# A change to a kernel

A Trainium2 kernel in raw Bass. Each change is traced through the code before it is run; then its result is given, and at the end why.

## The inputs

From the reference program:

~~~python
D_MODEL = 1024
BATCH = 1
SEQ = 256
DEPTH = 1
GDN_HEADS = 4
GDN_DK = 128
GDN_DV = 128
ML_HEADS = 4
ML_DK = 128
ML_DV = 128
CONV_WIDTH = 4
CHUNK = 64
GATE_SOFTCAP = 15.0
N_EXPERTS = 32
TOP_K = 4
D_EXPERT = 1024
SWIGLU_LIMIT = 7.0
SWIGLU_ALPHA = 1.702
EXPERT_BLOCK = 256
NORM_EPS = 1e-6
GDN_QK = GDN_HEADS * GDN_DK
GDN_V = GDN_HEADS * GDN_DV
ML_QK = ML_HEADS * ML_DK
ML_V = ML_HEADS * ML_DV
IN_WIDTHS = (GDN_QK, GDN_QK, GDN_V, GDN_V, GDN_HEADS, GDN_HEADS,
             ML_QK, ML_QK, ML_V, ML_V, ML_HEADS, ML_HEADS,
             D_MODEL, D_MODEL)
D_IN = sum(IN_WIDTHS)
SPLIT_POINTS = [int(s) for s in np.cumsum(IN_WIDTHS)[:-1]]
kernel_name = "hybrid_gdn_mlstm_moe_block"
~~~

The reference program's inputs, by name, type and shape:

~~~text
x: float32 [1, 256, 1024]
norm_mix: float32 [1, 1024]
w_in: float32 [1, 1024, 6160]
gdn_conv: float32 [1, 4, 1536]
gdn_a_log: float32 [1, 4]
gdn_dt_bias: float32 [1, 4]
gdn_norm: float32 [1, 128]
ml_conv: float32 [1, 4, 1024]
ml_b_i: float32 [1, 4]
ml_b_f: float32 [1, 4]
ml_norm: float32 [1, 512]
w_up_gdn: float32 [1, 512, 1024]
w_up_ml: float32 [1, 512, 1024]
w_out: float32 [1, 1024, 1024]
norm_ffn: float32 [1, 1024]
w_router: float32 [1, 1024, 32]
b_router: float32 [1, 32]
w_gate_up: float32 [1, 32, 1024, 2048]
b_gate_up: float32 [1, 32, 2048]
w_down: float32 [1, 32, 1024, 1024]
b_down: float32 [1, 32, 1024]
norm_final: float32 [1024]
~~~

## The kernel

This version passes the check below. Parts that the changes do not touch are left out, as marked.

~~~python
from contextlib import ExitStack
import concourse.bass as bass
from concourse import mybir
F32 = mybir.dt.float32
I32 = mybir.dt.int32
U32 = mybir.dt.uint32
BF16 = mybir.dt.bfloat16
ALU = mybir.AluOpType
ACT = mybir.ActivationFunctionType
AX = mybir.AxisListType
P = 128
GATE_SOFTCAP = 15.0
SWIGLU_LIMIT = 7.0
SWIGLU_ALPHA = 1.702
TOP_K = 4
NORM_EPS = 1e-6
HALF = 512
SLOTS = 64
# ... lines 19 to 22 left out
TAPS = 4
def decoder_layer(nc, x, norm_mix, w_in, gdn_conv, gdn_a_log, gdn_dt_bias, gdn_norm, ml_conv,
                  ml_b_i, ml_b_f, ml_norm, w_up_gdn, w_up_ml, w_out, norm_ffn, w_router,
                  b_router, w_gate_up, b_gate_up, w_down, b_down, norm_final, out):
    _, S, D = x.shape
    E = w_router.shape[2]
    FE = w_down.shape[2]
    H = gdn_a_log.shape[1]
    DH = gdn_norm.shape[1]
    T = S // P
    KC = D // P
    HC = H * DH // P
    assert DH == P and T == 2 and D == 1024 and FE == D and H == 4 and E == 32
    MORE = S // SLOTS - 1
    EXTRA = 16
    assert S * TOP_K // (SLOTS + 1) < EXTRA + 1
    FIXED = 4
    STAND_IN = E - FIXED - 1
    LONE, HEAVY, SECOND, LEFT = E - 2, E - 1, E, E + 1
# ... lines 42 to 44 left out
    N_GROUPS = len(GROUPS)
# ... lines 46 to 61 left out
    UP_FIRST = N_IN
    OUT_FIRST = UP_FIRST + 4
# ... lines 64 to 69 left out
        doubles.extend((DN, col, side) for side in range(2) for col in weights_of(g))
# ... lines 71 to 86 left out
    released.extend((DN, col, side) for side in range(2) for col in weights_of(N_GROUPS - 1))
# ... lines 88 to 92 left out
    with ExitStack() as ctx:
# ... lines 94 to 96 left out
        def sem(name):
            if name not in sems:
                sems[name] = ctx.enter_context(nc.semaphore(name))
            return sems[name]
# ... lines 101 to 111 left out
        xs = sb("xs", [P, T, D])
        hn = sb("hn", [P, T, D])
# ... lines 114 to 135 left out
        ident = sb("ident", [P, P])
        triu = mixer_only(P)
        striu = sb("striu", [P, P])
        ones = sb("ones", [P, P])
# ... lines 140 to 150 left out
        brt = sb("brt", [P, E])
        wr = sb("wr", [P, KC, E])
# ... lines 153 to 170 left out
        rstd = sb("rstd", [P, 2 * H])
        lg = sb("lg", [P, T, E])
        mx8 = sb("mx8", [P, T, 8])
        ix8 = sb("ix8", [P, T, 8], U32)
        ixf = sb("ixf", [P, T, 8])
        g4 = sb("g4", [P, T, TOP_K])
        gsum = sb("gsum", [P, T])
        eiota = sb("eiota", [P, E])
        siota = sb("siota", [P, SLOTS])
        chosen = sb("chosen", [P, T, E])
        gates = sb("gates", [P, T, E])
        dead_k = kd0[:, :, :].rearrange("p h i -> p (h i)")
# ... lines 183 to 185 left out
        XCOLS = LEFT + EXTRA
        posx = sb("posx", [P, T, XCOLS])
        gatex = sb("gatex", [P, T, XCOLS])
        expert_at = sb("expert_at", [P, XCOLS])
        pick = sb("pick", [3 * E, XCOLS])
        pickrow = sb("pickrow", [3 * E, 1])
        picked = sb("picked", [3 * E, 2, SLOTS], BF16)
# ... lines 193 to 201 left out
        ids = sb("ids", [1, XCOLS], I32)
        ecol = sb("ecol", [P, 1])
        rankT = cvm[0:E, 2 * HC - 2, :]
        eq = dead_k[:, S:S + T * TOP_K * E].rearrange("p (t j e) -> p t j e", t=T, j=TOP_K)
# ... lines 206 to 213 left out
        bank = [ctx.enter_context(nc.psum_tensor(f"bank{i}", [P, HALF], F32)) for i in range(4)]
        bank45 = ctx.enter_context(nc.psum_tensor("bank45", [P, 2, HALF], F32))
        bank67 = ctx.enter_context(nc.psum_tensor("bank67", [P, 2, HALF], F32))
        B = [b[:, :] for b in bank] + [bank45[:, 0, :], bank45[:, 1, :], bank67[:, 0, :], bank67[:, 1, :]]
        onehot = ltm[:, 0, :, :]
        weighted = ltm[:, 1, :, :]
        scat = ltm[:, 2, :, :]
        xT = cvg[:, 0:4, :].rearrange("p a (b s) -> p (a b) s", b=2)
        act = cvg[:, 4:8, :].rearrange("p (e a) s -> p e (a s)", e=2)
        actT = cvg[:, 8:12, :].rearrange("p (e a) s -> p e (a s)", e=2)
        glu_g = cvm[:, 0:2, :].rearrange("p a s -> p (a s)")
        glu_u = cvm[:, 2:4, :].rearrange("p a s -> p (a s)")
        glu_s = cvm[:, 4:6, :].rearrange("p a s -> p (a s)")
        scat_left = onehot
# ... lines 228 to 234 stand in the diff
        def double(d):
            return ring[:, ring_order[place_of[d] % DOUBLES], :]
        def full(place):
            if place < MIXER_PLACES:
                return f"w_full{2 * place}", MOE_FIRST // RING
            return f"ring_full{place}", 0
        def left_here(eng, place, n):
            name, before = full(place)
            eng.wait_ge(sem(name), n * 16 + 16 * (before + len([i for i in range(len(doubles)) if ring_order[i % DOUBLES] == place]) + 1))
# ... lines 244 to 248 left out
        def gate_up_done(eng, g, e):
            if g == SHARED and e == 0:
                eng.wait_ge(sem("shared_first_done"), 1)
            else:
                done_with(eng, (GU, LONE if g == N_GROUPS else weights_of(g)[min(e, len(weights_of(g)) - 1)], KC // 2 - 1))
# ... lines 254 to 268 left out
        def _(sp):
            for t in range(T):
                sp.dma_start(xs[:, t, :], x.rearrange("b (t p) d -> p (b t) d", p=P)[:, t, :]).then_inc(sem(f"x{t}_loaded"), 16)
            at = 0
            for src, name in ((gdn_conv, "l w (c p) -> (l w c) p"), (ml_conv, "l w (c p) -> (l w c) p"),
                              (norm_mix, "l (c p) -> (l c) p"), (norm_ffn, "l (c p) -> (l c) p")):
                v = src.rearrange(name, p=P)
                sp.dma_start(prm[at:at + v.shape[0], :], v).then_inc(sem("prm_loaded"), 16)
# ... lines 277 to 282 left out
            def fetch(i, e):
                kind, col, part = doubles[i]
# ... lines 285 to 288 left out
            for j in range(MOE_FIRST):
                if j >= RING:
                    sp.wait_ge(sem("piece_done"), j - RING + 1)
# ... lines 292 to 301 left out
            for i in range(1, DOUBLES):
                s = ring_order[i]
                if s == 5:
                    sp.wait_ge(sem("piece_done"), N_IN - 1)
                elif s == 8:
                    sp.wait_ge(sem("piece_done"), N_IN)
                elif s == 9:
                    sp.wait_ge(sem("piece_done"), MOE_FIRST)
                elif s in (6, 7):
                    sp.wait_ge(sem("og_ready"), T)
                else:
                    sp.wait_ge(sem("piece_done"), UP_FIRST + 2 * s + 2)
# ... lines 314 to 316 left out
            for i in range(DOUBLES, len(doubles)):
                col = doubles[i][1]
# ... lines 319 to 323 left out
                fetch(i, expert[col])
            left = left_count(sp)
            with sp.If(left > 0):
                with sp.Fori(0, left) as n:
                    one = sp.value_load(ids[0:1, bass.ds(LEFT + n, 1)], min_val=0, max_val=E - 1)
# ... lines 329 to 333 left out
            for t in range(T):
                sp.wait_ge(sem("result_ready"), t + 1)
                sp.dma_start(out.rearrange("b (t p) d -> p (b t) d", p=P)[:, t, :], hn[:, t, :]).then_inc(sem("stored"), 16)
            sp.wait_ge(sem("stored"), 16 * T)
        @block.gpsimd
        def _(pool):
            n = [0]
            def link(ins):
                n[0] += 1
                ins.then_inc(sem("pool_step"), 1)
                pool.wait_ge(sem("pool_step"), n[0])
            link(pool.memset(ident[:, :], 0.0))
            pool.affine_select(out=ident[:, :], in_=ident[:, :], compare_op=ALU.not_equal, fill=1.0, base=0,
                               pattern=[[-1, P]], channel_multiplier=1).then_inc(sem("ident_ready"), 1)
            link(pool.memset(ones[:, :], 1.0))
            pool.affine_select(out=triu[:, :], in_=ones[:, :], compare_op=ALU.is_ge, fill=0.0, base=0,
                               pattern=[[1, P]], channel_multiplier=-1).then_inc(sem("masks_ready"), 1)
            pool.affine_select(out=striu[:, :], in_=ones[:, :], compare_op=ALU.is_ge, fill=0.0, base=-1,
                               pattern=[[1, P]], channel_multiplier=-1).then_inc(sem("masks_ready"), 1)
            link(pool.memset(level[:, :, :], 0.0))
            for m, s in enumerate(LEVELS):
                v = level[:, m, :].rearrange("p (b h r) -> p b h r", h=2, r=s)[:, :, 1, :]
                link(pool.memset(v, -1.0))
                link(pool.affine_select(out=v, in_=v, compare_op=ALU.is_ge, fill=0.0, base=0,
                                        pattern=[[-2 * s, P // (2 * s)], [0, s]], channel_multiplier=1))
                pool.affine_select(out=v, in_=v, compare_op=ALU.is_ge, fill=0.0, base=s - 1,
                                   pattern=[[2 * s, P // (2 * s)], [0, s]],
# ... lines 361 to 367 stand in the diff
            link(pool.iota(expert_at[:, 0:FIXED], [[1, FIXED]], base=STAND_IN + 1, channel_multiplier=0,
                           allow_small_or_imprecise_dtypes=True))
            link(pool.iota(expert_at[:, FIXED:E], [[1, E - FIXED]], base=0, channel_multiplier=0,
                           allow_small_or_imprecise_dtypes=True))
            for i in range(3):
                ins = pool.iota(pickrow[i * E:(i + 1) * E, :], [[1, 1]], base=0, channel_multiplier=1,
                                allow_small_or_imprecise_dtypes=True)
                if i < 2:
                    link(ins)
            ins.then_inc(sem("tables_ready"), 1)
            pool.wait_ge(sem("expert_bias"), 48)
            for i in range(3):
                own = slice(i * E, (i + 1) * E)
# ... lines 381 to 386 left out
        TABLES = 4
        assert MOE_FIRST % RING == 0
        @block.tensor
        def _(pe):
            def proj(j):
                dst = B[6 + j % 2]
                landed(pe, j)
# ... lines 394 to 397 left out
                w = slot3(j % RING, KC)
                for c in range(2):
                    for k in range(KC):
# ... lines 401 to 404 left out
                        mm = pe.matmul(dst[:, c * S:(c + 1) * S], lhs, rhs, start=(k == 0), stop=(k == KC - 1))
                mm.then_inc(sem("piece_done"), 1)
# ... lines 407 to 425 left out
            def keep_busy(n, at=7):
                for i in range(n):
                    pe.matmul(B[at][:, 0:P], ident[:, :], ident[:, :], start=True, stop=True)
            keep_busy(12)
            pe.wait_ge(sem("prm_loaded"), 64)
            pe.transpose(B[4][:, 0:96], prm[:, :], ident[0:96, 0:96]).then_inc(sem("prm_turned"), 1)
# ... lines 432 to 449 left out
            pe.matmul(B[5][:, 64 + 2 * H:64 + 4 * H], triu[:, :], g8[:, 1, :], start=True, stop=False,
                      skip_group_check=True)
            pe.matmul(B[5][:, 64 + 3 * H:64 + 4 * H], ones[:, :], g8[:, 0, H:2 * H], start=False, stop=True,
                      skip_group_check=True)
            pe.matmul(B[5][:, 96:96 + H], ones[:, :], g8[:, 0, 0:H], start=True, stop=True,
                      skip_group_check=True).then_inc(sem("cum_done"), 1)
# ... lines 456 to 577 left out
            def lift(i):
# ... lines 579 to 582 left out
                if i >= 1:
                    pe.wait_ge(sem("lift_taken"), i)
# ... lines 585 to 590 left out
                mm.then_inc(sem("piece_done"), 1)
            def lift_chunk(i, t, banks):
                landed(pe, UP_FIRST + 2 + i)
                w = slot3((UP_FIRST + 2 + i) % RING, HC)
                for c in range(4):
                    for k in range(HC):
                        at = (c % 2) * S + t * P
                        mm = pe.matmul(B[banks[c // 2]][:, at:at + P], w[:, k, c * P:(c + 1) * P],
                                       cvg[:, 2 * HC + k, t * P:(t + 1) * P], start=(k == 0), stop=(k == HC - 1))
                if t == T - 1:
                    mm.then_inc(sem("piece_done"), 1)
# ... lines 602 to 615 left out
            pe.wait_ge(sem("lift_taken"), 2)
            lift_chunk(0, 0, (6, 7))
            pe.wait_ge(sem("og_ready"), T)
            transposes([og[:, 1, h * P:(h + 1) * P] for h in range(H)], (2,), "og_turned")
            pe.wait_ge(sem("ogT_ready"), T)
            lift_chunk(0, 1, (6, 7))
            lift_chunk(1, 1, (4, 5))
            def out_product(i, k, t, n):
                kk = 2 * i + k
# ... lines 625 to 664 stand in the diff
                    pe.wait_ge(sem("gu_taken"), n * 2 + e)
                pe.wait_ge(sem("picked_ready"), n * 2 + 2)
                for half in range(2):
                    for side in range(2):
                        at = side * FE + half * HALF
                        pe.matmul(B[4 + half][side * SLOTS:(side + 1) * SLOTS, :], picked[:, e, :], bgu[:, at:at + HALF],
                                  start=True, stop=False, skip_group_check=True)
            def gate_up_row(k, e, w, after=None):
                for half in range(2):
                    for side in range(2):
                        at = side * FE + half * HALF
                        mm = pe.matmul(B[4 + half][side * SLOTS:(side + 1) * SLOTS, :], xT[:, k, e * SLOTS:(e + 1) * SLOTS],
                                       w[:, (k % 2) * PIECE + at:(k % 2) * PIECE + at + HALF], start=False,
                                       stop=(k == KC - 1), skip_group_check=True)
                return mm
            def gate_up(n, e):
                col = LONE if n == N_GROUPS else weights_of(n)[min(e, len(weights_of(n)) - 1)]
# ... lines 682 to 688 left out
                for i in range(KC // 2):
                    if n == 0 and e == 0 and i % 2 == 0:
                        pe.wait_ge(sem("xT_ready"), i // 2 + 1)
                    d = (GU, col, i)
# ... lines 693 to 697 left out
                    elif i == KC // 2 - 1:
                        mm.then_inc(sem("shared_first_done"), 1)
            def down(n, sides=(0, 1)):
# ... lines 701 to 703 left out
                for side in sides:
# ... lines 705 to 707 left out
                    for j in range(4):
                        at = j * P + side * SLOTS
                        for half in range(2):
                            for e in range(2):
                                mm = pe.matmul(B[6 + half][e * SLOTS:(e + 1) * SLOTS, :], actT[:, e, at:at + SLOTS],
                                               by_block(double(of[e]), 4)[:, j, half * HALF:(half + 1) * HALF],
                                               start=(side == 0 and j == 0), stop=(side == 1 and j == 3),
                                               skip_group_check=True)
                                if j == 3 and half == 1 and (e == 1 or of[0] != of[1]):
                                    mm.then_inc(sem("double_done"), 1)
            def down_lone(side, w):
                for j in range(4):
                    at = j * P + side * SLOTS
                    for half in range(2):
                        mm = pe.matmul(B[4 + half][half * SLOTS:(half + 1) * SLOTS, :], actT_left[:, at:at + SLOTS],
                                       by_block(w, 4)[:, j, half * HALF:(half + 1) * HALF],
                                       start=(side == 0 and j == 0), stop=(side == 1 and j == 3),
                                       skip_group_check=True)
                return mm
            def turn_act(n, e, to):
                pe.wait_ge(sem("act_ready"), n * 2 + (e + 1))
                by_row = act[:, e, :].rearrange("s (p j) -> s j p", j=4)
                for c in range(4):
                    mm = pe.transpose(B[to][:, c * P:(c + 1) * P], by_row[:, c, :], ident[:, :])
                mm.then_inc(sem("act_turned"), 1)
            def turn_weighted(n, to):
                pe.wait_ge(sem("weighted_ready"), n * (2 * T) + 2 * T)
                for t in range(T):
                    mm = pe.transpose(B[to][:, t * P:(t + 1) * P], weighted[:, t, :], ident[:, :])
                mm.then_inc(sem("weighted_turned"), 1)
            def scatter(n):
                pe.wait_ge(sem("y_copied"), n * 2 + 2)
                pe.wait_ge(sem("scat_ready"), n + 1)
                for t in range(T):
                    for half in range(2):
                        mm = pe.matmul(B[2 * t + half], scat[:, t, :], ysb[:, half * HALF:(half + 1) * HALF],
                                       start=False, stop=False, skip_group_check=True)
                mm.then_inc(sem("scattered"), 1)
            def seed_sums():
                pe.wait_ge(sem("bdn_loaded"), 16)
                pe.wait_ge(sem("items_ready"), 1)
                pe.wait_ge(sem("turned_copied"), 2)
                for t in range(T):
# ... lines 751 to 769 stand in the diff
            for t in range(T):
                pe.transpose(B[1][0:E, t * P:(t + 1) * P], lg[:, t, :], ident[:, :])
            for t in range(T):
                mm = pe.matmul(B[0][0:E, S:S + 1], chosen[:, t, :], ones[:, 0:1], start=(t == 0), stop=(t == T - 1))
            for t in range(T):
                mm = pe.matmul(B[0][:, S + 32:S + 32 + E], ones[:, :], chosen[:, t, :], start=(t == 0), stop=(t == T - 1))
            mm.then_inc(sem("counts_done"), 1)
            gate_up(0, 0)
            pe.wait_ge(sem("again_ready"), 1)
            pe.matmul(B[0][0:E, S + 8:S + 8 + MORE], striu[0:E, 0:E], again[:, :], start=True, stop=True)
            pe.matmul(B[0][:, S + 16:S + 16 + MORE], ones[0:E, :], again[:, :], start=True, stop=True).then_inc(sem("order_done"), 1)
            pe.wait_ge(sem("onehot_ready"), 4 * T)
            gather(1, 1)
            gather(1, 0)
# ... lines 784 to 788 left out
            for t in range(T):
                pe.matmul(B[0][:, 64 + t * EXTRA:64 + (t + 1) * EXTRA], rankT[:, t * P:(t + 1) * P], placed[:, :],
                          start=True, stop=False)
                pe.matmul(B[0][:, 64 + t * EXTRA:64 + (t + 1) * EXTRA], ones[0:E, :], shift[:, :], start=False, stop=True)
# ... lines 793 to 798 left out
            for n in range(1, N_GROUPS):
# ... lines 800 to 808 left out
                pe.wait_ge(sem("onehot_ready"), n * (2 * T) + 4 * T)
# ... lines 810 to 844 left out
            with pe.If(left > 0):
                with pe.Fori(0, left) as n:
                    pe.wait_ge(sem("picked_ready"), n + ROUNDS * 2 + 1)
                    for k in range(KC):
                        for t in range(T):
                            by_row = hn[:, t, :].rearrange("s (i p j) -> s i j p", p=P, j=2)
# ... lines 851 to 856 left out
                    for half in range(2):
                        for side in range(2):
                            at = side * FE + half * HALF
# ... lines 860 to 867 left out
                    by_row = act[:, 0, :].rearrange("s (p j) -> s j p", j=4)
# ... lines 869 to 880 left out
        def _(dve):
            steps = [0]
            def link(ins):
                steps[0] += 1
                ins.then_inc(sem("dve_step"), 1)
                dve.wait_ge(sem("dve_step"), steps[0])
            def signal(ins, name):
                ins.then_inc(sem(name), 1)
            def bc(ap, shape):
                return ap.to_broadcast(shape)
            dve.memset(rstd[:, :], 1.0).then_inc(sem("root_warm"), 1)
            link(dve.memset(sbias[:, H:2 * H], 0.0))
            def mean_square(norm, t):
                dve.wait_ge(sem("x_squared"), norm * T + t + 1)
                dve.tensor_scalar(ss[:, t:t + 1], ss[:, t:t + 1], 1.0 / D, NORM_EPS, ALU.mult,
                                  ALU.add).then_inc(sem("mean_square_ready"), 1)
            def normalised(norm, t, done):
                dve.wait_ge(sem("root_ready"), norm * T + t + 1)
                link(dve.reciprocal(rstd[:, t:t + 1], rstd[:, t:t + 1]))
                dve.tensor_scalar(hn[:, t, :], xs[:, t, :], rstd[:, t:t + 1], None, ALU.mult).then_inc(sem(done), 1)
# ... lines 901 to 924 left out
            def conv(j):
                for c in range(2):
                    i = 2 * j + c
                    if i < 2 * HC:
                        dst, col, stride = cvg[:, i, :], i, 3 * HC
                    elif i < 4 * HC:
                        dst, col, stride = cvm[:, i - 2 * HC, :], 3 * HC * TAPS + i - 2 * HC, 2 * HC
                    else:
                        dst, col, stride = cvg[:, i - 2 * HC, :], i - 2 * HC, 3 * HC
# ... lines 934 to 986 left out
            dve.tensor_tensor(d8, d8, bc(triu[:, :].unsqueeze(1), [P, H * T, P]), ALU.mult).then_inc(sem("decay_ready"), 1)
# ... lines 988 to 1011 left out
            def mask_level(m):
                dve.tensor_tensor(m8, l8, bc(level[:, m, :].unsqueeze(1), [P, H * T, P]), ALU.mult).then_inc(sem("level_ready"), 1)
# ... lines 1014 to 1078 left out
            dve.tensor_tensor(kd0[:, :, :], B[0].rearrange("p (h i) -> p h i", h=H),
                              bc(ex8[:, 0:H].unsqueeze(2), [P, H, P]), ALU.mult).then_inc(sem("kd_ready"), 1)
# ... lines 1081 to 1102 left out
            dve.tensor_scalar(ss[:, :], ss[:, :], 1.0 / DH, NORM_EPS, ALU.mult, ALU.add).then_inc(sem("ml_ms_ready"), 1)
# ... lines 1104 to 1133 left out
            def gdn_rows(t):
                head_norm(og, scr, t, t * H)
                v = ss[:, t * H:(t + 1) * H]
                dve.tensor_scalar(v, v, 1.0 / DH, NORM_EPS, ALU.mult, ALU.add).then_inc(sem("gdn_ms_ready"), 1)
# ... lines 1138 to 1147 left out
            def merge_m(i):
                dve.wait_ge(sem("piece_done"), UP_FIRST + i + 1)
# ... lines 1150 to 1155 left out
                ins.then_inc(sem("lift_taken"), 1)
# ... lines 1157 to 1163 left out
            link(dve.tensor_tensor(og3, B[1].rearrange("p (h i) -> p h i", h=H),
                                   bc(ex8[:, H:2 * H].unsqueeze(2), [P, H, P]), ALU.mult))
# ... lines 1166 to 1170 left out
            link(dve.tensor_tensor(og[:, 1, :], og[:, 1, :], B[2], ALU.add))
            gdn_rows(1)
            take_ogT(1)
            dve.wait_ge(sem("lift_taken"), 2)
            for i in range(2):
                dve.wait_ge(sem("piece_done"), UP_FIRST + 2 + i + 1)
                for b in range(2):
                    at = slice(4 * i + 2 * b, 4 * i + 2 * b + 2)
                    v = gate_g[:, at, :].rearrange("p c s -> p (c s)")
                    link(dve.tensor_tensor(v, v, B[(6, 4)[i] + b], ALU.mult))
                    ins = dve.tensor_tensor(v, v, gate_m[:, at, :].rearrange("p c s -> p (c s)"), ALU.add)
                    if b == 0:
                        link(ins)
                ins.then_inc(sem("lift_taken"), 1)
            def residual(t, done, wait=None):
                for n in range(2):
                    if wait:
                        wait(2 * t + n)
                    v = xs[:, t, n * HALF:(n + 1) * HALF]
                    ins = dve.tensor_tensor(v, v, B[2 * t + n], ALU.add)
                    if n == 0:
                        link(ins)
                ins.then_inc(sem(done), 1)
            def out_bank(i):
                if i < 2 * T - 1:
                    dve.wait_ge(sem("out_bank_done"), i + 1)
                else:
                    dve.wait_ge(sem("piece_done"), MOE_FIRST)
            fw = lambda k, n, m: bc(prmT[:, 88 + k:88 + k + n].unsqueeze(2), [P, n, m])
            def take_x2T(t):
                for b in range(2 * t, 2 * t + 2):
                    dve.wait_ge(sem("x2_turned"), b + 1)
# ... lines 1203 to 1216 stand in the diff
                for t in range(T):
                    for e, col in enumerate(cols_of(n)):
                        dve.tensor_scalar(onehot[:, t, e * SLOTS:(e + 1) * SLOTS], siota[:, :], posx[:, t, col:col + 1], None,
                                          ALU.is_equal).then_inc(sem("onehot_ready"), 1)
            def make_weighted(n):
                for t in range(T):
                    for e, col in enumerate(cols_of(n)):
                        dve.tensor_scalar(weighted[:, t, e * SLOTS:(e + 1) * SLOTS], siota[:, :], posx[:, t, col:col + 1],
                                          gatex[:, t, col:col + 1], ALU.is_equal,
                                          ALU.mult).then_inc(sem("weighted_ready"), 1)
            def make_picked(n):
                for e, col in enumerate(cols_of(n)):
                    dve.tensor_copy(picked[:, e, :], bc(pick[:, col:col + 1], [3 * E, SLOTS])).then_inc(sem("picked_ready"), 1)
            def take_xT(n, b, count):
                dve.wait_ge(sem("gathered"), count)
                dve.tensor_tensor(xT[:, 4 * b:4 * b + 4, :], B[6 + b].rearrange("p (k s) -> p k s", k=4),
                                  bc(ffn_rows[:, 4 * b:4 * b + 4].unsqueeze(2), [P, 4, P]), ALU.mult).then_inc(sem("xT_ready"), 1)
            def glu(n, e):
# ... lines 1235 to 1245 left out
                dve.scalar_tensor_tensor(out=glu_u, in0=glu_u, scalar=1.0, in1=glu_g, op0=ALU.add,
# ... lines 1247 to 1253 left out
            def match_experts(first, end):
                return dve.tensor_scalar(pick[:, first:end], expert_at[0:3 * E, first:end], pickrow[:, :], None, ALU.is_equal)
            def swap_heavy(table, second_shift):
                v = table[:, :, 0:E]
                link(dve.tensor_tensor(moved[:, :, :], v, bc(at_heavy[:, :].unsqueeze(1), [P, T, E]), ALU.mult))
                link(dve.tensor_reduce(of_heavy[:, :], moved[:, :, :], AX.X, ALU.add))
                link(dve.tensor_copy(of_last[:, :], table[:, :, HEAVY]))
                link(dve.tensor_tensor(v, v, moved[:, :, :], ALU.subtract))
                for t in range(T):
                    ins = dve.scalar_tensor_tensor(out=table[:, t, 0:E], in0=at_heavy[:, :], scalar=of_last[:, t:t + 1],
                                                   in1=table[:, t, 0:E], op0=ALU.mult, op1=ALU.add)
                link(ins)
                dve.tensor_copy(table[:, :, HEAVY], of_heavy[:, :])
# ... lines 1267 to 1302 stand in the diff
            link(dve.tensor_tensor(g4[:, :, :], g4[:, :, :], bc(gsum[:, :].unsqueeze(2), [P, T, TOP_K]), ALU.mult))
            link(dve.tensor_tensor(eq, eq, bc(g4[:, :, :].unsqueeze(3), [P, T, TOP_K, E]), ALU.mult))
            dve.tensor_reduce(gates[:, :, :], eq.rearrange("p t j e -> p t e j"), AX.X, ALU.add).then_inc(sem("gates_ready"), 1)
            take_xT(0, 0, 1)
            take_xT(0, 1, 2)
            dve.wait_ge(sem("gates_ready"), 1)
            dve.tensor_copy(gatex[:, :, 0:FIXED], gates[:, :, E - FIXED:E])
            link(dve.tensor_copy(gatex[:, :, FIXED:E], gates[:, :, 0:E - FIXED]))
# ... lines 1311 to 1315 left out
            make_onehot(1)
            link(dve.memset(load8[:, E - FIXED:E], -1.0))
            link(dve.tensor_copy(load8[:, 0:E - FIXED], B[0][:, S + 32:S + 32 + E - FIXED]))
            link(dve.max(top8[:, :], load8[:, :]))
            link(dve.max_index(top8i[:, :], top8[:, :], load8[:, :]))
            link(dve.tensor_copy(heavy[:, :], top8i[:, 0:1]))
            dve.tensor_scalar(at_heavy[:, :], expert_at[:, 0:E], heavy[:, :], None, ALU.is_equal)
            link(dve.tensor_scalar(heavy_col[:, :], ecol[0:E, :], heavy[0:E, :], None, ALU.not_equal))
            for r in range(MORE):
                link(dve.tensor_scalar(again[:, r:r + 1], cntc[:, :], float((r + 1) * SLOTS), None, ALU.is_gt))
            dve.tensor_tensor(again[:, 0:1], again[:, 0:1], heavy_col[:, :], ALU.mult).then_inc(sem("again_ready"), 1)
            swap_heavy(posx, -float(SLOTS))
            swap_heavy(gatex, 0.0)
            dve.tensor_scalar(expert_at[:, SECOND:SECOND + 1], heavy[:, :], 0.0, None, ALU.add)
            link(dve.tensor_scalar(shift27[:, :], heavy[:, :], -1.0, float(STAND_IN), ALU.mult, ALU.add))
            link(dve.scalar_tensor_tensor(out=expert_at[:, 0:E], in0=at_heavy[:, :], scalar=shift27[:, :],
                                          in1=expert_at[:, 0:E], op0=ALU.mult, op1=ALU.add))
# ... lines 1333 to 1337 left out
            for r in range(MORE):
                for q in range(r):
                    link(dve.tensor_tensor(order[:, r:r + 1], order[:, r:r + 1], totals[0:E, q:q + 1], ALU.add))
            for r in range(MORE):
                link(dve.tensor_scalar(place[:, r, :], eiota[0:E, 0:EXTRA], order[:, r:r + 1], again[:, r:r + 1],
                                       ALU.is_equal, ALU.mult))
            link(dve.tensor_reduce(placed[:, :], place[:, :, :].rearrange("p r k -> p k r"), AX.X, ALU.add))
            link(dve.tensor_scalar(shift[:, :], place[:, 0, :], -float(SLOTS), None, ALU.mult))
            for r in range(1, MORE):
                ins = dve.scalar_tensor_tensor(out=shift[:, :], in0=place[:, r, :], scalar=-float((r + 1) * SLOTS),
                                               in1=shift[:, :], op0=ALU.mult, op1=ALU.add)
                if r < MORE - 1:
                    link(ins)
            ins.then_inc(sem("placed_ready"), 1)
            link(dve.tensor_reduce(cnt[:, 0:1], totals[:, :], AX.X, ALU.add))
            link(dve.tensor_copy(n_left[:, :], cnt[:, 0:1]))
            done_with(dve, (GU, 1, 0))
            make_picked(1)
            glu(0, 1)
            take_xT(1, 1, 3)
            take_xT(1, 0, 4)
# ... lines 1359 to 1365 stand in the diff
            take_scat(0, 1)
            for n in range(1, N_GROUPS):
                dve.wait_ge(sem("gathered"), n * 2 + 2)
                make_onehot(n + 1)
                make_weighted(n)
                glu(n, 0)
                glu(n, 1)
                make_picked(n + 1)
# ... lines 1374 to 1382 left out
            dve.tensor_copy(ysb[SLOTS:P, HALF:D], B[5][SLOTS:P, :]).then_inc(sem("y_copied"), 1)
            left = left_count(dve)
            with dve.If(left > 0):
                with dve.Fori(0, left) as n:
                    dve.wait_ge(sem("sums_done"), n * T + T)
                    for t in range(T):
                        for e in range(2):
                            pos = posx[:, t, bass.ds(LEFT + n, 1)]
                            dve.tensor_scalar(onehot[:, t, e * SLOTS:(e + 1) * SLOTS], siota[:, :], pos, None,
                                              ALU.is_equal).then_inc(sem("onehot_ready"), 1)
                            dve.tensor_scalar(weighted[:, t, e * SLOTS:(e + 1) * SLOTS], siota[:, :], pos,
                                              gatex[:, t, bass.ds(LEFT + n, 1)], ALU.is_equal,
                                              ALU.mult).then_inc(sem("weighted_ready"), 1)
                    dve.wait_ge(sem("onehot_ready"), n * (2 * T) + (ROUNDS + 1) * 2 * T)
                    dve.wait_ge(sem("weighted_ready"), n * (2 * T) + (ROUNDS + 1) * 2 * T)
                    dve.tensor_copy(picked[:, 0, :], bc(pick[:, bass.ds(LEFT + n, 1)], [3 * E, SLOTS])).then_inc(sem("picked_ready"), 1)
                    dve.wait_ge(sem("weighted_turned"), n + ROUNDS + 1)
                    for b in range(2):
                        dve.tensor_tensor(xT[:, 4 * b:4 * b + 4, :], B[6 + b].rearrange("p (k s) -> p k s", k=4),
                                          bc(ffn_rows[:, 4 * b:4 * b + 4].unsqueeze(2), [P, 4, P]),
# ... lines 1403 to 1426 left out
            for t in range(T):
                dve.wait_ge(sem("root_ready"), 2 * T + t + 1)
# ... lines 1429 to 1432 left out
        def _(se):
            se.wait_ge(sem("root_warm"), 1)
            se.activation(rstd[:, :], rstd[:, :], ACT.Sqrt).then_inc(sem("root_warmed"), 1)
            se.dma_start(wsc[:, :, 0:2 * H], w_in_v[:, :, c_ga:c_ga + 2 * H]).then_inc(sem("scal_loaded"), 16)
            se.dma_start(wsc[:, :, 2 * H:4 * H], w_in_v[:, :, c_mi:c_mi + 2 * H]).then_inc(sem("scal_loaded"), 16)
            def squares(t):
                se.activation(hn[:, t, :], xs[:, t, :], ACT.Square, accum_out=ss[:, t:t + 1]).then_inc(sem("x_squared"), 1)
            def root(norm, t):
                se.wait_ge(sem("mean_square_ready"), norm * T + t + 1)
                se.activation(rstd[:, t:t + 1], ss[:, t:t + 1], ACT.Sqrt).then_inc(sem("root_ready"), 1)
# ... lines 1443 to 1449 left out
            se.dma_start(brt[:, :], b_router.rearrange("l c -> (l c)").partition_broadcast(P)).then_inc(sem("tail_params"), 16)
            se.dma_start(fnorm[:, :], norm_final.partition_broadcast(P)).then_inc(sem("tail_params"), 16)
            se.dma_start(wr[:, :, :], w_router.rearrange("l (k p) e -> p (l k) e", p=P)).then_inc(sem("tail_params"), 16)
            se.dma_start(ffn_rows[:, :].rearrange("p (i j) -> p i j", j=2),
                         norm_ffn.rearrange("l (i p j) -> p (l i) j", p=P, j=2)).then_inc(sem("ffn_rows_loaded"), 16)
# ... lines 1455 to 1464 left out
            def tap3(j):
                se.wait_ge(sem("piece_done"), j + 1)
                for c in range(2):
                    i = 2 * j + c
                    if i < 2 * HC:
                        dst, col, stride = cvg[:, i, :], i, 3 * HC
                    elif i < 4 * HC:
                        dst, col, stride = cvm[:, i - 2 * HC, :], 3 * HC * TAPS + i - 2 * HC, 2 * HC
                    else:
                        dst, col, stride = cvg[:, i - 2 * HC, :], i - 2 * HC, 3 * HC
                    at = col + (TAPS - 1) * stride
                    se.activation(dst, B[6 + j % 2][:, c * S:(c + 1) * S], ACT.Identity,
                                  scale=prmT[:, at:at + 1]).then_inc(sem("conv_tap3"), 1)
# ... lines 1478 to 1530 left out
            for j in range(CONV_PIECES, N_IN):
                se.wait_ge(sem("piece_done"), j + 1)
# ... lines 1533 to 1543 left out
                if j == 18:
                    se.wait_ge(sem("ml_ms_ready"), 1)
                    se.activation(rstd[:, :], ss[:, :], ACT.Sqrt).then_inc(sem("ml_root"), 1)
            for t in range(T):
                se.wait_ge(sem("gdn_ms_ready"), t + 1)
                se.activation(rstd[:, t * H:(t + 1) * H], ss[:, t * H:(t + 1) * H], ACT.Sqrt).then_inc(sem("gdn_root"), 1)
            for t in range(T):
                se.wait_ge(sem("x2_ready"), t + 1)
# ... lines 1552 to 1560 left out
            def take_turned(n, e, at):
                se.wait_ge(sem("act_turned"), n * 2 + (e + 1))
                se.activation(actT[:, e, :], B[at], ACT.Identity).then_inc(sem("turned_copied"), 1)
            def take_y(n):
                down_done(se, n)
                for half in range(2):
                    se.activation(ysb[:, half * HALF:(half + 1) * HALF], B[6 + half], ACT.Identity).then_inc(sem("y_copied"), 1)
# ... lines 1568 to 1584 left out
            se.activation(ysb[0:SLOTS, 0:HALF], B[4][0:SLOTS, :], ACT.Identity).then_inc(sem("y_copied"), 1)
            left = left_count(se)
            with se.If(left > 0):
                with se.Fori(0, left) as n:
# ... lines 1589 to 1593 left out
                    se.activation(ysb[0:SLOTS, 0:HALF], B[4][0:SLOTS, :], ACT.Identity).then_inc(sem("y_copied"), 1)
                    se.activation(ysb[SLOTS:P, HALF:D], B[5][SLOTS:P, :], ACT.Identity).then_inc(sem("y_copied"), 1)
            se.activation(rstd[:, :], rstd[:, :], ACT.Sqrt).then_inc(sem("root_warmed"), 1)
# ... lines 1597 to 1618 left out
~~~

## The check

Each version is built for the chip and then run in the instruction-level simulator with its race detector on. The run must end, and the outputs must be finite and agree with the reference within bounds. A version can fail by a data race, a semaphore race, a deadlock, NaN or inf, wrong values, a read of memory that it has not written, or a refusal by the build. The simulator fills memory that was never written with NaN and refuses most reads of bytes that still belong to an earlier tile.

## Change 1, to the kernel above

~~~diff
--- before.py
+++ after.py
@@ -228,7 +228,6 @@
         actT_left = act[:, 1, :]
         ysb = vb[:, :, :, :].rearrange("p h t i -> p (h t i)")
         bdn = ysb[0:E, :]
-        logitsT = dead_k[0:E, 0:S]
         x2T = cvg[:, 0:KC, :]
         def landed(eng, j):
             eng.wait_ge(sem(f"w_full{j % RING}"), 16 * (j // RING + 1))
@@ -361,7 +360,7 @@
                                    channel_multiplier=-1).then_inc(sem("levels_ready"), 1)
             pool.iota(eiota[:, :], [[1, E]], base=0, channel_multiplier=0,
                       allow_small_or_imprecise_dtypes=True).then_inc(sem("tables_ready"), 1)
-            pool.iota(siota[:, :], [[1, SLOTS]], base=0, channel_multiplier=0,
+            pool.iota(siota[:, :], [[1, SLOTS]], base=1, channel_multiplier=0,
                       allow_small_or_imprecise_dtypes=True).then_inc(sem("tables_ready"), 1)
             pool.iota(ecol[:, :], [[1, 1]], base=0, channel_multiplier=1,
                       allow_small_or_imprecise_dtypes=True).then_inc(sem("tables_ready"), 1)
@@ -625,40 +624,46 @@
                 return pe.matmul(B[2 * t + n], gate_g[:, kk, t * P:(t + 1) * P],
                                  slot3((OUT_FIRST + i) % RING, 2)[:, k, n * HALF:(n + 1) * HALF],
                                  start=(kk == 0), stop=(kk == KC - 1))
-            for i in range(3):
-                pe.wait_ge(sem("lift_taken"), 3 + i // 2)
-                landed(pe, OUT_FIRST + i)
-                for k in range(2):
-                    for t in range(T):
-                        for n in range(2):
-                            mm = out_product(i, k, t, n)
-                mm.then_inc(sem("piece_done"), 1)
-            landed(pe, OUT_FIRST + 3)
-            for t in range(T):
-                for n in range(2):
-                    for k in range(2):
-                        mm = out_product(3, k, t, n)
-                    mm.then_inc(sem("piece_done" if (t, n) == (T - 1, 1) else "out_bank_done"), 1)
-            for t in range(T):
+            def turn_x2(t):
                 pe.wait_ge(sem("x2_ready"), t + 1)
                 transposes([xs[:, t, k * P:(k + 1) * P] for k in range(KC)], [4 + 2 * t, 5 + 2 * t], "x2_turned")
+            def router(t):
+                for k in range(KC):
+                    if k % 4 == 0:
+                        pe.wait_ge(sem("x2T_ready"), 2 * t + k // 4 + 1)
+                    mm = pe.matmul(B[t][:, 0:E], x2T[:, k, t * P:(t + 1) * P], wr[:, k, :], start=(k == 0), stop=(k == KC - 1))
+                mm.then_inc(sem("logits_done"), 1)
+            rank_cols = [slice((T + t) * E, (T + t + 1) * E) for t in range(T)]
             pe.wait_ge(sem("tail_params"), 16 * 5)
             for t in range(T):
-                pe.wait_ge(sem("x2T_ready"), 2 * (t + 1))
-                for k in range(KC):
-                    mm = pe.matmul(B[0][0:E, t * P:(t + 1) * P], wr[:, k, :], x2T[:, k, t * P:(t + 1) * P],
-                                   start=(k == 0), stop=(k == KC - 1))
-            mm.then_inc(sem("logitsT_done"), 1)
-            pe.wait_ge(sem("logitsT_ready"), 1)
-            for t in range(T):
-                mm = pe.transpose(B[1][:, t * E:(t + 1) * E], logitsT[:, t * P:(t + 1) * P], ident[0:E, 0:E])
-            mm.then_inc(sem("logits_done"), 1)
+                for n in range(2):
+                    if (t, n) == (1, 1):
+                        turn_x2(0)
+                    for i in range(4):
+                        if (t, n) == (0, 0):
+                            pe.wait_ge(sem("lift_taken"), 3 + i // 2)
+                            landed(pe, OUT_FIRST + i)
+                        for k in range(2):
+                            mm = out_product(i, k, t, n)
+                        if (t, n) == (1, 1):
+                            mm.then_inc(sem("piece_done"), 1)
+                            if i == 1:
+                                router(0)
+                    if (t, n) != (1, 1):
+                        mm.then_inc(sem("out_bank_done"), 1)
+            pe.wait_ge(sem("chosen_ready"), 1)
+            pe.matmul(B[1][:, rank_cols[0]], striu[:, :], chosen[:, 0, :], start=True, stop=True).then_inc(sem("ranks_done"), 1)
+            turn_x2(1)
+            pe.matmul(B[1][:, rank_cols[1]], ones[:, :], chosen[:, 0, :], start=True, stop=False, skip_group_check=True)
+            router(1)
+            def gather_one(k, t):
+                by_row = hn[:, t, :].rearrange("s (i p j) -> s i j p", p=P, j=2)
+                return pe.matmul(B[6 + k // 4][:, (k % 4) * P:(k % 4 + 1) * P], by_row[:, k // 2, k % 2, :],
+                                 onehot[:, t, :], start=(t == 0), stop=(t == T - 1), skip_group_check=True)
             def gather(n, b):
                 for k in range(KC // 2 * b, KC // 2 * (b + 1)):
                     for t in range(T):
-                        by_row = hn[:, t, :].rearrange("s (i p j) -> s i j p", p=P, j=2)
-                        mm = pe.matmul(B[6 + b][:, (k % 4) * P:(k % 4 + 1) * P], by_row[:, k // 2, k % 2, :],
-                                       onehot[:, t, :], start=(t == 0), stop=(t == T - 1))
+                        mm = gather_one(k, t)
                 mm.then_inc(sem("gathered"), 1)
             def open_gate_up(n, e):
                 if n or e:
@@ -751,19 +756,23 @@
                     for half in range(2):
                         pe.matmul(B[2 * t + half], gatesT[:, t * P:(t + 1) * P], bdn[:, half * HALF:(half + 1) * HALF],
                                   start=True, stop=False, skip_group_check=True)
+            pe.wait_ge(sem("onehot_ready"), T)
+            pe.wait_ge(sem("h2_ready"), 1)
+            for k in range(KC):
+                gather_one(k, 0)
             pe.wait_ge(sem("bgu_split"), 3)
             open_gate_up(0, 0)
-            pe.wait_ge(sem("chosen_ready"), 1)
-            at = T * E
-            pe.matmul(B[1][:, at:at + E], striu[:, :], chosen[:, 0, :], start=True, stop=True)
-            pe.matmul(B[1][:, at + E:at + 2 * E], striu[:, :], chosen[:, 1, :], start=True, stop=False)
-            pe.matmul(B[1][:, at + E:at + 2 * E], ones[:, :], chosen[:, 0, :], start=False,
-                      stop=True).then_inc(sem("ranks_done"), 1)
-            keep_busy(6)
+            keep_busy(4, 2)
+            pe.wait_ge(sem("chosen_ready"), T)
+            pe.matmul(B[1][:, rank_cols[1]], striu[:, :], chosen[:, 1, :], start=False, stop=True,
+                      skip_group_check=True).then_inc(sem("ranks_done"), 1)
+            keep_busy(3, 2)
             pe.wait_ge(sem("onehot_ready"), 2 * T)
             pe.wait_ge(sem("h2_ready"), T)
-            gather(0, 0)
-            gather(0, 1)
+            for k in range(KC):
+                mm = gather_one(k, 1)
+                if k % 4 == 3:
+                    mm.then_inc(sem("gathered"), 1)
             pe.wait_ge(sem("gates_ready"), 1)
             for t in range(T):
                 pe.transpose(B[0][0:E, t * P:(t + 1) * P], gates[:, t, :], ident[:, :])
@@ -1203,14 +1212,6 @@
                     k = 4 * (b % 2)
                     dve.tensor_tensor(x2T[:, k:k + 4, t * P:(t + 1) * P], B[4 + b].rearrange("p (k i) -> p k i", k=4),
                                       fw(k, 4, P), ALU.mult).then_inc(sem("x2T_ready"), 1)
-            residual(0, "x2_ready", out_bank)
-            mean_square(1, 0)
-            residual(1, "x2_ready", out_bank)
-            take_x2T(0)
-            take_x2T(1)
-            mean_square(1, 1)
-            for t in range(T):
-                normalised(1, t, "h2_ready")
             def cols_of(n):
                 return (LONE, LONE) if n == N_GROUPS else GROUPS[n]
             def make_onehot(n):
@@ -1267,36 +1268,61 @@
                 link(dve.tensor_scalar(table[:, :, SECOND], of_heavy[:, :], second_shift, None, ALU.add))
             dve.wait_ge(sem("tables_ready"), TABLES)
             dve.wait_ge(sem("ffn_rows_loaded"), 16)
+            def take_logits(t):
+                dve.wait_ge(sem("logits_done"), t + 1)
+                link(dve.scalar_tensor_tensor(out=lg[:, t, :], in0=B[t][:, 0:E], scalar=rstd[:, t:t + 1],
+                                              in1=brt[:, :], op0=ALU.mult, op1=ALU.add))
+                link(dve.max(mx8[:, t, :], lg[:, t, :]))
+                link(dve.max_index(ix8[:, t, :], mx8[:, t, :], lg[:, t, :]))
+                link(dve.tensor_copy(ixf[:, t, :], ix8[:, t, :]))
+                link(dve.tensor_tensor(eq[:, t], bc(eiota[:, :].unsqueeze(1), [P, TOP_K, E]),
+                                       bc(ixf[:, t, 0:TOP_K].unsqueeze(2), [P, TOP_K, E]), ALU.is_equal))
+                dve.tensor_reduce(chosen[:, t, :], eq[:, t].rearrange("p j e -> p e j"), AX.X, ALU.add).then_inc(sem("chosen_ready"), 1)
+            def first_rows(t):
+                dve.wait_ge(sem("chosen_ready"), t + 1)
+                dve.wait_ge(sem("ranks_done"), t + 1)
+                at = (T + t) * E + E - FIXED
+                link(dve.scalar_tensor_tensor(out=posx[:, t, 0:FIXED], in0=B[1][:, at:at + FIXED], scalar=1.0,
+                                              in1=chosen[:, t, E - FIXED:E], op0=ALU.add, op1=ALU.mult))
+                for e, col in enumerate(cols_of(0)):
+                    dve.tensor_scalar(onehot[:, t, e * SLOTS:(e + 1) * SLOTS], siota[:, :], posx[:, t, col:col + 1], None,
+                                      ALU.is_equal).then_inc(sem("onehot_ready"), 1)
+            def residual_half(t, n):
+                out_bank(2 * t + n)
+                v = xs[:, t, n * HALF:(n + 1) * HALF]
+                return dve.tensor_tensor(v, v, B[2 * t + n], ALU.add)
+            def root_inverse(t):
+                dve.wait_ge(sem("root_ready"), T + t + 1)
+                link(dve.reciprocal(rstd[:, t:t + 1], rstd[:, t:t + 1]))
+            def rows_normed(t):
+                dve.tensor_scalar(hn[:, t, :], xs[:, t, :], rstd[:, t:t + 1], None, ALU.mult).then_inc(sem("h2_ready"), 1)
+            dve.wait_ge(sem("tables_ready"), TABLES)
+            dve.wait_ge(sem("ffn_rows_loaded"), 16)
             link(match_experts(0, FIXED))
+            dve.memset(posx[:, :, E:], -1.0)
+            link(dve.memset(gatex[:, :, E:], 0.0))
+            link(residual_half(0, 0))
+            residual_half(0, 1).then_inc(sem("x2_ready"), 1)
+            mean_square(1, 0)
+            root_inverse(0)
+            rows_normed(0)
             make_picked(0)
-            dve.wait_ge(sem("logitsT_done"), 1)
-            dve.tensor_copy(logitsT, B[0][0:E, 0:S]).then_inc(sem("logitsT_ready"), 1)
-            dve.wait_ge(sem("logits_done"), 1)
-            for t in range(T):
-                ins = dve.scalar_tensor_tensor(out=lg[:, t, :], in0=B[1][:, t * E:(t + 1) * E], scalar=rstd[:, t:t + 1],
-                                               in1=brt[:, :], op0=ALU.mult, op1=ALU.add)
-            link(ins)
-            for t in range(T):
-                ins = dve.max(mx8[:, t, :], lg[:, t, :])
-            link(ins)
-            for t in range(T):
-                ins = dve.max_index(ix8[:, t, :], mx8[:, t, :], lg[:, t, :])
-            link(ins)
-            link(dve.tensor_copy(ixf[:, :, :], ix8[:, :, :]))
-            link(dve.tensor_tensor(eq, bc(eiota[:, :].unsqueeze(1).unsqueeze(1), [P, T, TOP_K, E]),
-                                   bc(ixf[:, :, 0:TOP_K].unsqueeze(3), [P, T, TOP_K, E]), ALU.is_equal))
-            dve.tensor_reduce(chosen[:, :, :], eq.rearrange("p t j e -> p t e j"), AX.X, ALU.add).then_inc(sem("chosen_ready"), 1)
+            link(residual_half(1, 0))
+            take_x2T(0)
+            take_logits(0)
+            residual_half(1, 1).then_inc(sem("x2_ready"), 1)
+            take_x2T(1)
+            first_rows(0)
+            mean_square(1, 1)
+            root_inverse(1)
+            take_logits(1)
+            rows_normed(1)
+            first_rows(1)
             dve.tensor_tensor(g4[:, :, :], mx8[:, :, 0:TOP_K], bc(mx8[:, :, 0:1], [P, T, TOP_K]),
                               ALU.subtract).then_inc(sem("top_ready"), 1)
-            dve.memset(posx[:, :, E:], -1.0)
-            link(dve.memset(gatex[:, :, E:], 0.0))
-            dve.wait_ge(sem("chosen_ready"), 1)
-            dve.wait_ge(sem("ranks_done"), 1)
             link(dve.scalar_tensor_tensor(out=lg[:, :, :], in0=B[1][:, T * E:2 * T * E].rearrange("p (t e) -> p t e", t=T),
                                           scalar=1.0, in1=chosen[:, :, :], op0=ALU.add, op1=ALU.mult))
-            dve.tensor_scalar(posx[:, :, 0:FIXED], lg[:, :, E - FIXED:E], -1.0, None, ALU.add)
-            link(dve.tensor_scalar(posx[:, :, FIXED:E], lg[:, :, 0:E - FIXED], -1.0, None, ALU.add))
-            make_onehot(0)
+            link(dve.tensor_copy(posx[:, :, FIXED:E], lg[:, :, 0:E - FIXED]))
             dve.wait_ge(sem("top_exp"), 1)
             link(dve.tensor_reduce(gsum[:, :], g4[:, :, :], AX.X, ALU.add))
             link(dve.reciprocal(gsum[:, :], gsum[:, :]))
@@ -1359,7 +1385,7 @@
             dve.wait_ge(sem("extra_done"), 1)
             x3 = lambda at: B[0][:, at:at + T * EXTRA].rearrange("p (t k) -> p t k", t=T)
             dve.tensor_copy(gatex[:, :, LEFT:XCOLS], x3(32))
-            dve.tensor_scalar(posx[:, :, LEFT:XCOLS], x3(64), -1.0, None, ALU.add)
+            dve.tensor_copy(posx[:, :, LEFT:XCOLS], x3(64))
             link(dve.tensor_copy(expert_at[:, LEFT:XCOLS], B[0][:, 96:96 + EXTRA]))
             link(match_experts(FIXED, XCOLS))
             dve.tensor_copy(ids[:, :], expert_at[0:1, :]).then_inc(sem("items_ready"), 1)
~~~

### Trace

1. Hunks in order.
- `logitsT` is deleted.
- `siota` starts at 1 instead of 0.
- The PE output product is reordered to one bank at a time (B[0], B[1], B[2], B[3]). `turn_x2(0)` and `router(0)` sit inside the last bank's loop.
- Ranks are split per token tile in B[1]: columns 64..95 for tile 0 and 96..127 for tile 1. `router(t)` writes B[t] columns 0..31.
- `gather` for group 0 is split into a tile-0 pass and a tile-1 pass over B[6] and B[7].
- The DVE residual block is removed and rewritten as `take_logits`, `first_rows`, `residual_half`, `root_inverse` and `rows_normed`.
- `posx` now holds rank+1 and loses its `-1.0` adds, in the extras too.

2. Removed names. `logitsT_done` and `logitsT_ready` lose their increments and their waits together in the printed lines. `logits_done` now counts 1 and 2, and `take_logits(t)` waits for `t + 1`. The old `make_onehot(0)` is replaced by `first_rows(0)` and `first_rows(1)`, each giving two `onehot_ready` increments. Four in all is what `2 * T` needs, and `make_onehot(1)` still brings the total to `4 * T`.

3. Position encoding. A chosen token of rank 0 gives (0+1)*1 = 1, which matches `siota` base 1. An unchosen token gives 0 and matches nothing in 1..64. Rank 63 gives 64, the last slot, and rank 64 gives 65, outside. For the heavy expert, `second_shift` -64 turns 65 into 1. In the extras, x3(64) with shift -(r+1)*64 gives the same 1-based form. The memset to -1 matches nothing. The encoding is consistent.

4. Could the output product deadlock? On bank (0,0), `landed` is asked for all of OUT_FIRST..OUT_FIRST+3 before any of these pieces bumps `piece_done`. The widths give 24 input pieces of 256 columns, so UP_FIRST is 24 and OUT_FIRST 28. The wait `UP_FIRST + 2 * s + 2` for place s, with two ring slots per place, fits a RING of 8. Piece 31 then needs `piece_done` 24, long past. `out_bank_done` rises to 1, 2, 3 after the first three banks, and the fourth bank adds four `piece_done`, reaching MOE_FIRST at i = 3.

5. The PE and DVE handshakes by hand.
- `turn_x2(0)` needs `x2_ready` 1, which DVE gives after `out_bank_done` 2.
- `router(0)` at i = 1 needs `x2T_ready` 1 and 2. DVE gives these in `take_x2T(0)`, after `residual_half(1, 0)`, which needs `out_bank_done` 3, already given.
- `take_logits(0)` then needs `logits_done` 1.
- `residual_half(1, 1)` needs `piece_done` MOE_FIRST, and PE reaches that without DVE after `router(0)`.
- PE then waits for `chosen_ready` 1, which came from `take_logits(0)`.
- `turn_x2(1)` needs `x2_ready` 2. `take_x2T(1)` follows on DVE, then `first_rows(0)` with `ranks_done` 1.
No cycle appears.

6. Reuse of B[0] by `router(0)`: bank 0 was read by `residual_half(0, 0)`, linked before `x2_ready` 1, and PE waited for that in `turn_x2(0)`. While `take_logits(0)` reads B[0], PE is writing B[3] and then waits for `chosen_ready`. That bank has one user at a time. Whether `gate_g` shares bytes with `x2T` (`cvg[:, 0:KC, :]`) lies in omitted lines, so the earlier write of `x2T` cannot be judged there.

7. Does anything keep B[1] to one engine? PE issues the tile-0 rank with `.then_inc(sem("ranks_done"), 1)`, then `turn_x2(1)`, then the `ones` matmul into B[1] columns 96..127, then `router(1)` into B[1] columns 0..31. `router(1)` waits only for `x2T_ready` 3 before k = 0 and 4 before k = 4. DVE issues `take_x2T(1)`, whose two operations raise exactly those counts, and next `first_rows(0)`, whose `in0=B[1][:, at:at + FIXED]` has at = 64 + 28 = 92. Its waits are `chosen_ready` 1 and `ranks_done` 1, both met earlier.

8. So DVE reads bank 1, columns 92..95, while PE is free to write columns 0..31 of the same bank on the same partitions. No semaphore from that DVE read reaches PE before `router(1)`. The first later one is `onehot_ready` T, waited for after `router(1)`. The completion of the second `take_x2T` operation releases both the last four router matmuls and the DVE read, so they meet in time almost surely. The Trainium skill's PSUM page says that TensorE writing and VectorE reading one bank and quadrant collide even at disjoint columns, and are not arbitrated. This is an unordered pair, a bank conflict.

9. Accumulation in B[1]. The `ones` matmul opens columns 96..127 with `start=True, stop=False`. Then `router(1)` at k = 0 uses `start=True` in the same bank over all 128 partitions. The PSUM page states that `first_mm` clears the written bits of the whole 2 KiB bank on the quadrants written. The closing matmul `striu ... start=False` therefore finds clear bits at 96..127 and overwrites. Tile-1 ranks lose the tile-0 counts, so tile-1 tokens collide in slots with tile-0 tokens. This is a second fault, in values.

10. The gather. `gather_one(k, 0)` for k = 0..3 writes four column blocks of B[6], each with `start=True`. After k = 3 only columns 384..511 keep their bits. In the later t = 1 pass with `start=False`, k = 0, 1, 2 overwrite and k = 3 adds. B[7] behaves likewise for k = 4..7. Six of eight blocks lose tile 0's rows. `skip_group_check=True` changes no bit. The old loop finished t = 0 and t = 1 for one k before the next start, and so kept its sums.

11. Remaining places.
- `keep_busy(4, 2)` uses B[2], already read by `residual_half(1, 0)` before `x2_ready` 2.
- The tile-0 gather reuses B[6] and B[7] after `onehot_ready` 2, which follows `take_x2T(1)`.
- `first_rows(1)` reads B[1] after `ranks_done` 2, when PE only touches B[2], B[6] and B[7].
- DVE operands take one PSUM input each, which is legal.
- `rstd` is linked before each use as a scalar.

12. Weighing. Three faults stand: the unordered bank-1 access of `first_rows(0)` against `router(1)`, the cleared rank sum, and the cleared gather sums. The latter two are finite wrong numbers that show at the final comparison. The bank conflict arises earlier in the run and on practically every schedule, so the race detector is expected to stop the run there. Wrong values are the fallback if it looks only at overlapping bytes.

Verdict before the run: it fails with a data race (chance of passing: 5 in 100).

### Result

The version failed with a data race.

~~~text
PsumBankConflict: PSUM bank conflict (core 0): DVE READ(bank1) and the earlier PE WRITE(bank1) both use PSUM bank 1, partitions 0-31, and nothing orders them: the earlier instruction is PE instruction #863 and engine DVE is only synchronized with PE instructions through #862.
Prior Instruction I-2566 :  PE Matmult out=[dt.float32@bank1_set+96:[[512, 128], [1, 32]]] in=[dt.float32@chosen_set:[[64, 128], [1, 32]], dt.float32@ones_set:[[128, 128], [1, 128]]] start_tensor_calc=True stop_tensor_calc=False tile_size=(128, 128) tile_position=(0, 0) 
Current Instruction I-6003 : DVE TensorScalarPtr wait:S[ranks_done]>=1 out=[dt.float32@posx_set:[[98, 128], [1, 4]]] in=[dt.float32@bank1_set+92:[[512, 128], [1, 4]], 1, dt.float32@chosen_set+28:[[64, 128], [1, 4]]] op0=AluOpType.add reverse0=False op1=AluOpType.mult reverse1=False apply_transpose=False is_tensor_scalar_addr=False is_scalar_tensor_tensor=True is_tensor_tensor_scan=False negate_second_output=False  update:S[dve_step]++1
~~~

## Trying a fix

Steps 7 and 8 found this unordered use of bank 1. PE #863, the `ones` matmul at column 96, is the message's writer; `first_rows(0)` reads at column 92. PE is unsynchronized there. Steps 9 and 10 give the start-flag faults, mended too; `router(1)` needs another bank.

~~~diff
--- before.py
+++ after.py
@@ -632,5 +632,5 @@
                     if k % 4 == 0:
                         pe.wait_ge(sem("x2T_ready"), 2 * t + k // 4 + 1)
-                    mm = pe.matmul(B[t][:, 0:E], x2T[:, k, t * P:(t + 1) * P], wr[:, k, :], start=(k == 0), stop=(k == KC - 1))
+                    mm = pe.matmul(B[0][:, 0:E], x2T[:, k, t * P:(t + 1) * P], wr[:, k, :], start=(k == 0), stop=(k == KC - 1))
                 mm.then_inc(sem("logits_done"), 1)
             rank_cols = [slice((T + t) * E, (T + t + 1) * E) for t in range(T)]
@@ -655,10 +655,9 @@
             pe.matmul(B[1][:, rank_cols[0]], striu[:, :], chosen[:, 0, :], start=True, stop=True).then_inc(sem("ranks_done"), 1)
             turn_x2(1)
-            pe.matmul(B[1][:, rank_cols[1]], ones[:, :], chosen[:, 0, :], start=True, stop=False, skip_group_check=True)
             router(1)
             def gather_one(k, t):
                 by_row = hn[:, t, :].rearrange("s (i p j) -> s i j p", p=P, j=2)
                 return pe.matmul(B[6 + k // 4][:, (k % 4) * P:(k % 4 + 1) * P], by_row[:, k // 2, k % 2, :],
-                                 onehot[:, t, :], start=(t == 0), stop=(t == T - 1), skip_group_check=True)
+                                 onehot[:, t, :], start=(t == 0 and k % 4 == 0), stop=(t == T - 1), skip_group_check=True)
             def gather(n, b):
                 for k in range(KC // 2 * b, KC // 2 * (b + 1)):
@@ -765,4 +764,5 @@
             keep_busy(4, 2)
             pe.wait_ge(sem("chosen_ready"), T)
+            pe.matmul(B[1][:, rank_cols[1]], ones[:, :], chosen[:, 0, :], start=True, stop=False, skip_group_check=True)
             pe.matmul(B[1][:, rank_cols[1]], striu[:, :], chosen[:, 1, :], start=False, stop=True,
                       skip_group_check=True).then_inc(sem("ranks_done"), 1)
@@ -1271,5 +1271,5 @@
             def take_logits(t):
                 dve.wait_ge(sem("logits_done"), t + 1)
-                link(dve.scalar_tensor_tensor(out=lg[:, t, :], in0=B[t][:, 0:E], scalar=rstd[:, t:t + 1],
+                link(dve.scalar_tensor_tensor(out=lg[:, t, :], in0=B[0][:, 0:E], scalar=rstd[:, t:t + 1],
                                               in1=brt[:, :], op0=ALU.mult, op1=ALU.add))
                 link(dve.max(mx8[:, t, :], lg[:, t, :]))
~~~

PE reaches the moved `ones` matmul after `onehot_ready` T, hence after the bank 1 read, and its sum with `striu` has no start between. `router(1)` reuses B[0] after `chosen_ready` 1, which follows the linked logits read. One start per gather bank clears its bits; later blocks overwrite first, then add. No semaphore count changes. The remaining risk is a fault in left-out ScalarE lines or later banks that the early stop hid. Chance of passing: 85 in 100.

The patched version passed the check.

The run confirms the patch as a whole; it was not run on a chip. It cures the fault: `router(1)` in B[0] follows the linked logits read, and the `ones` matmul follows `onehot_ready` T. Only that matmul's early issue is given up. The start-flag edits were not tested alone. "`router(1)` needs another bank" is too strong: waiting for `onehot_ready` T before it would also order it in B[1].

## Why change 1 failed

The deciding rule, from the message and the Trainium skill's PSUM page, goes by bank and 32-partition quadrant, so disjoint columns do not help. Before the change all rank matmuls preceded the single `ranks_done`, and DVE read only after the last of them. After it, `ranks_done` 1 covers only the tile-0 matmul, and no wait orders the later `ones` matmul against the read in `first_rows(0)`.

A chip can be harmed: the page says such overlap raises `PSUM_COLLISION` and mostly gives a reader wrong data. Whether these two overlap in time there is not run.

The trace in hindsight. The trace's forecast was right, and steps 7 and 8 decided it. Steps 8 and 12 name `router(1)` as the partner, while the message names the earlier `ones` matmul, which step 7 had listed but not paired. The `router(1)` pair is unordered too, but the message does not report it. Step 8's "almost surely" is a guess about time that the run does not show; the missing order alone is what the message reports.

Steps 9 and 10 recount correctly, but neither fault was run alone. The patched version has neither: its `ones` and `striu` matmuls are adjacent, and each gather bank gets one start.

The result settles step 12's doubt about overlapping bytes. Step 4's RING of 8 rests on left-out lines, and step 6 leaves the `gate_g` aliasing open.

To carry over. When a change splits one PSUM result into parts signalled separately, check every PE write issued after the first signal for sharing a bank and quadrant with the early DVE read with no wait that orders it after that read, and for a `start=True` that clears a group still open there.
